# A change to a kernel

A Trainium2 kernel in Tile. Each change is traced through the code before it is run; then its result is given, and at the end why.

## The inputs

From the reference program:

~~~python
D_MODEL = 1024
BATCH = 1
SEQ = 128
DEPTH = 2
DEC_BATCH = 1
DEC_SEQ = 1024
PAST_LEN = 128
GRID_W = 64
HEAD_DIM = 64
A_HEADS = 8
A_KV_HEADS = 2
A_GROUP = A_HEADS // A_KV_HEADS
B_HEADS = 4
WINDOW = 128
BLOCK = 128
N_BAND = -(-WINDOW // BLOCK)
ROPE_BASE = 10000.0
ATT_SIZES = [A_HEADS * HEAD_DIM, A_KV_HEADS * HEAD_DIM, A_KV_HEADS * HEAD_DIM,
             B_HEADS * 2 * HEAD_DIM, B_HEADS * 2 * HEAD_DIM, B_HEADS * 2 * HEAD_DIM]
ATT_IN = sum(ATT_SIZES)
ATT_OUT = A_HEADS * HEAD_DIM + B_HEADS * 2 * HEAD_DIM
D_RNN = 1280
RNN_BLOCKS = 10
RNN_BW = D_RNN // RNN_BLOCKS
CONV_W = 4
CONV_LEFT = (CONV_W - 1) // 2
RGLRU_C = 8.0
D_FF = 4 * D_MODEL
N_ATT = (DEPTH + 1) // 2
N_REC = DEPTH // 2
EPS = 1e-6
SCALE = HEAD_DIM ** -0.5
NEG = -1e30
kernel_name = 'hybrid_diffusion_prefix_step'
F32 = jnp.float32
~~~

The reference program's inputs, by name, type and shape:

~~~text
x_prompt: float32 [1, 128, 1024]
x_sample: float32 [1, 1024, 1024]
cache_a_k: float32 [1, 1, 128, 2, 64]
cache_a_v: float32 [1, 1, 128, 2, 64]
cache_b_k: float32 [1, 1, 128, 4, 128]
cache_b_v: float32 [1, 1, 128, 4, 128]
state_fwd: float32 [1, 1, 1280]
state_bwd: float32 [1, 1, 1280]
c: float32 [1, 1024]
c_ctx: float32 [1024]
norm1: float32 [2, 1024]
norm2: float32 [2, 1024]
w_ada: float32 [2, 1024, 6144]
b_ada: float32 [2, 6144]
w_mlp1: float32 [2, 1024, 4096]
w_mlp2: float32 [2, 4096, 1024]
att_w_in: float32 [1, 1024, 2304]
att_w_out: float32 [1, 1024, 1024]
att_sink: float32 [1, 8]
att_lam_qk: float32 [1, 4, 64]
att_subln: float32 [1, 128]
rec_w_in: float32 [1, 1024, 2560]
rec_conv_w: float32 [1, 4, 1280]
rec_conv_b: float32 [1, 1280]
rec_w_a: float32 [1, 2, 10, 128, 128]
rec_b_a: float32 [1, 2, 1280]
rec_w_x: float32 [1, 2, 10, 128, 128]
rec_b_x: float32 [1, 2, 1280]
rec_lam: float32 [1, 2, 1280]
rec_w_out: float32 [1, 1280, 1024]
final_norm: float32 [1024]
~~~

## The kernel

This version passes the check below. Parts that the changes do not touch are left out, as marked.

~~~python
from contextlib import ExitStack
import concourse.bass as bass
import concourse.tile as tile
from concourse import bass_isa, mybir
from concourse._compat import with_exitstack
F32 = mybir.dt.float32
F16 = mybir.dt.float16
BF16 = mybir.dt.bfloat16
I32 = mybir.dt.int32
AF = mybir.ActivationFunctionType
ALU = mybir.AluOpType
AX = mybir.AxisListType.X
PSUM = bass.MemoryType.PSUM
DRAM = bass.MemoryType.DRAM
P = 128
D = 1024
KD = D // P
LAT = 1024
CTX = 128
NT = LAT + CTX
CH = ((0, 512), (512, 1024), (1024, 1152))
STREAM = (0, 0, 1)
BLKS = ((0, 1, 2, 3), (4, 5, 6, 7), (8,))
SEG = ((0, LAT), (LAT, NT))
NRB = 10
DRNN = NRB * P
DFF = 4096
EPS = 1e-6
# ... lines 29 to 34 stand in the diff
        self.ctx = ctx
        pool = self.pool = lambda n, b, **k: ctx.enter_context(tc.tile_pool(name=n, bufs=b, **k))
        self.c = pool("const", 1)
        self.sm = pool("small", 6)
        self.hk = pool("hk", 1)
        self.dram = pool("dram", 1, space=DRAM)
        self.acc = pool("acc", 1, space=PSUM)
        self.turn = 0
        self.loads = self.nc.sync
        self.pss = pool("pss", 1, space=PSUM)
# ... lines 45 to 49 left out
    def bank(self, i=None):
        if i is None:
            i = self.bturn = 1 - self.bturn
        return self.pss.tile([P, 512], F32, tag=f"bank{i}", name=f"bank{i}")
    def acct(self, i=None):
        if i is None:
            i = self.turn = 1 - self.turn
        return self.acc.tile([P, 1536], F32, tag=f"acc{i}", name=f"acc{i}")
    def pow2(self, q, mx, top):
        v = self.nc.vector
        qi = q.bitcast(I32)
        v.tensor_scalar(q[:, 0:1], mx, 1e-12, None, op0=ALU.max)
        v.tensor_scalar(qi[:, 0:1], qi[:, 0:1], 0x7F800000, None, op0=ALU.bitwise_and)
        v.tensor_scalar(qi[:, 0:1], qi[:, 0:1], -1.0, float((253 + top) << 23), op0=ALU.mult, op1=ALU.add)
        v.tensor_scalar(qi[:, 1:2], qi[:, 0:1], -1.0, float(254 << 23), op0=ALU.mult, op1=ALU.add)
    def absmax(self, out, src, nfree=None):
        t = self.small(2, "am")
        self.nc.vector.tensor_reduce(t[:, 0:1], src, axis=nfree or AX, op=ALU.max, apply_absolute_value=True)
        self.nc.gpsimd.partition_all_reduce(out, t[:, 0:1], channels=P, reduce_op=bass_isa.ReduceOp.absmax)
    def rsqrt_guess(self, y, v, n):
        self.nc.gpsimd.tensor_tensor(y, v, self.mhalf[:, :n], op=ALU.pow)
    def rsqrt_step(self, y, v, n):
        e = self.nc.vector
        b = self.sm.tile([P, 12], F32, tag="rsq", name="rsq")[:, :n]
        e.tensor_tensor(b, y, y, op=ALU.mult)
        e.scalar_tensor_tensor(b, b, -0.5, v, op0=ALU.mult, op1=ALU.mult)
        e.scalar_tensor_tensor(y, b, 1.5, y, op0=ALU.add, op1=ALU.mult)
# ... lines 77 to 79 left out
    def split(self, hi, lo, src, s=None, eng=None):
        nc = self.nc
        if s is None:
            nc.scalar.activation(hi, src, AF.Copy)
            (eng or nc.vector).tensor_tensor(lo, src, hi, op=ALU.subtract)
        else:
            nc.scalar.activation(hi, src, AF.Copy, scale=s)
            nc.vector.scalar_tensor_tensor(lo, src, s, hi, op0=ALU.mult, op1=ALU.subtract)
    def wset(self, pool, name, size, stg, pairs, **kw):
        self.stg, self.wp, self.wsize = pool("stg" + name, stg, **kw), pool("wp" + name, pairs, **kw), size
    def stage(self, ap, kt, m):
        st = self.stg.tile([P, self.wsize], F32, tag="st", name="st")
        v = st[:, :kt * m].rearrange("p (k m) -> p k m", k=kt)
        self.loads.dma_start(out=v, in_=ap)
        return st, v
    def load_w(self, ap, kt, m):
        st, _ = self.stage(ap, kt, m)
# ... lines 97 to 114 left out
    def gemm(self, out, ws, hs, chunks=CH):
# ... lines 116 to 118 left out
    def setup(self):
        nc, a = self.nc, self.a
        ctx, tc = self.ctx, self.tc
        self.ident = self.ctile(P, "ident")
# ... lines 123 to 131 left out
        with tc.tile_pool(name="rows", bufs=1) as rp:
# ... lines 133 to 139 left out
                o = self.ctile(r, name + "T")
# ... lines 141 to 163 left out
            self.sc = self.ctile([P, KD, 32], "sc")
# ... lines 165 to 170 left out
    def small_prep(self):
# ... lines 172 to 178 left out
        nc.scalar.activation(e, z, AF.Exp, scale=-1.0)
        v.tensor_scalar(s, e, 2.0, None, op0=ALU.add)
        v.reciprocal(s, s)
# ... lines 182 to 184 left out
        v.memset(acc, 2.0 / 17.0)
        for n in (15, 13, 11, 9, 7, 5, 3, 1):
            v.tensor_tensor(acc, acc, w, op=ALU.mult)
            v.tensor_scalar(acc, acc, 2.0 / n, None, op0=ALU.add)
        v.tensor_tensor(acc, acc, s, op=ALU.mult)
        v.tensor_scalar(z, lam, -1.0, 0.0, op0=ALU.mult, op1=ALU.max)
        v.tensor_tensor(acc, acc, z, op=ALU.add)
# ... lines 192 to 218 stand in the diff
        for c in range(2):
            nc.vector.tensor_tensor(m[:, :, :, c], src[:, :, :, c], b, op=ALU.add)
        yield
    def norm_params(self, l, which):
        nc = self.nc
        v = nc.vector
        o = 0 if which == 1 else 24
        shift, scale = self.mod[l][:, o:o + 8, :], self.mod[l][:, o + 8:o + 16, :]
        key = f"n{l}{which}"
        AB = self.ctile([P, 2, KD, 2], "AB" + key)
        z = self.ctile(8, "z" + key)
        A, B = AB[:, 0], AB[:, 1]
        g = self.norm[which, l].unsqueeze(2).to_broadcast([P, KD, 2])
        v.scalar_tensor_tensor(A, scale, 1.0, g, op0=ALU.add, op1=ALU.mult)
        v.tensor_copy(B, shift)
        t = self.small(4, "npm")
        v.tensor_reduce(t[:, 0:2], AB.rearrange("p a k s -> p a (k s)"), axis=AX, op=ALU.max, apply_absolute_value=True)
        nc.gpsimd.partition_all_reduce(t[:, 2:4], t[:, 0:2], channels=P, reduce_op=bass_isa.ReduceOp.absmax)
        v.tensor_scalar(z[:, 3:5], t[:, 2:4], 32.0, None, op0=ALU.mult)
        v.tensor_tensor(z[:, 5:6], z[:, 3:4], t[:, 3:4], op=ALU.add)
        v.tensor_tensor(z[:, 2:3], z[:, 3:4], z[:, 4:5], op=ALU.add)
        self.pow2(z, z[:, 5:6], 14)
# ... lines 241 to 266 left out
    def finish_chunk(self, X, sq, rst, c, m, tp):
# ... lines 268 to 277 left out
        if m == KD - 1:
# ... lines 279 to 283 left out
            nb = len(bl)
# ... lines 285 to 312 left out
    def mlp(self, l, X, np_, sq, rst, tp, hp):
# ... lines 314 to 316 left out
        A, B, z, gate = np_
        NG = DFF // 512
        def up(g):
# ... lines 320 to 337 left out
            def wk(c, m):
                hi, lo, _ = Ws[c]
# ... lines 340 to 378 left out
    def attention_in_order(self, es, np_):
        nc, a, tc = self.nc, self.a, self.tc
        v = nc.vector
        A, B, z, gate = np_
# ... lines 383 to 385 left out
        KW = NT + CTX
        pool = lambda n, b: es.enter_context(tc.tile_pool(name=n, bufs=b))
        one = pool("a1", 1)
        two = pool("a2", 2)
        cs_t = one.tile([P, 2, LAT], F32, tag="rope", name="rope")
        nc.sync.dma_start(out=cs_t, in_=a["consts"][:, 3 * P:3 * P + 2 * LAT].rearrange("p (a t) -> p a t", a=2))
        cos, sin = cs_t[:, 0], cs_t[:, 1]
        tmp = lambda: two.tile([P, KW], F32, tag="t", name="t", bufs=1)
        mk = tmp()[:, :2 * P].rearrange("p (a t) -> p a t", a=2)
        nc.sync.dma_start(out=mk, in_=a["consts"][:, P:3 * P].rearrange("p (a t) -> p a t", a=2))
        mkb = one.tile([P, 3, P], BF16, tag="mkb", name="mkb")
        v.tensor_copy(mkb[:, 0:2], mk)
        v.tensor_copy(mkb[:, 2], self.ident)
        lamt = tmp()[:, :384].rearrange("p (a e) -> p a e", a=6)
        nc.sync.dma_start(out=lamt[:, 0:4], in_=a["att_lam_qk"][0].partition_broadcast(P))
        sink = one.tile([P, 8], F32, tag="sink", name="sink")
        nc.sync.dma_start(out=sink, in_=a["att_sink"][0].partition_broadcast(P))
        lz = one.tile([P, 8], F32, tag="lz", name="lz")
        lp = lamt[:, 4:6]
        v.tensor_tensor(lp, lamt[:, 0:4:2], lamt[:, 1:4:2], op=ALU.mult)
        v.tensor_reduce(lz[:, 0:2], lp, axis=AX, op=ALU.add)
        nc.scalar.activation(lz[:, 0:2], lz[:, 0:2], AF.Exp)
# ... lines 408 to 419 stand in the diff
            nc.sync.dma_start(out=t[:, :w], in_=cap[n][:, c0:c0 + w])
            return t[:, :w]
        cm = one.tile([P, 8], F32, tag="cm", name="cm")
        for i, n in enumerate(("a_k", "b_k", "a_v", "b_v")):
            w = cap[n].shape[1]
            t = tmp()
            nc.sync.dma_start(out=t[:, :w], in_=cap[n])
            v.tensor_reduce(cm[:, i:i + 1], t[:, :w], axis=AX, op=ALU.max, apply_absolute_value=True)
        nc.gpsimd.partition_all_reduce(cm[:, 4:8], cm[:, 0:4], channels=P, reduce_op=bass_isa.ReduceOp.absmax)
        def bound(q, wq, mult, cache, top):
            v.tensor_scalar(q[:, 2:3], wq[:, 2:3], H2, 32.0 * mult, op0=ALU.mult, op1=ALU.mult)
            if cache is not None:
                v.tensor_tensor(q[:, 2:3], q[:, 2:3], cache, op=ALU.max)
            self.pow2(q[:, 0:2], q[:, 2:3], top)
            v.tensor_tensor(q[:, 2:3], invh, wq[:, 1:2], op=ALU.mult)
            v.tensor_tensor(q[:, 3:4], q[:, 2:3], q[:, 0:1], op=ALU.mult)
        nbv = self.o[5][0, 0].rearrange("t h d -> t (h d)")
        nbk = self.o[4][0, 0].rearrange("t h d -> t (h d)")
        nav = self.o[3][0, 0].rearrange("t h d -> t (h d)")
        nak = self.o[2][0, 0].rearrange("t h d -> t (h d)")
        oD = self.dram.tile([8, P, 2, NT], F16, tag="oD", name="oD")
# ... lines 441 to 489 stand in the diff
            nc.gpsimd.tensor_tensor(H[:, 1, :n], t[:, :n], H[:, 0, :n], op=ALU.subtract)
            yield
            yield
# ... lines 493 to 567 stand in the diff
                                    nc.tensor.matmul(ps[:, blk * P:(blk + 1) * P], self.h[kk][x][:, blk * P:(blk + 1) * P], W.v[y][:, kk, :],
# ... lines 569 to 597 stand in the diff
                    u.pieces, u.vbl, u.masks = [(0, 9 * P, P)], [9], []
                else:
                    b0, b1 = max(0, n - 1), min(7, n + 1)
                    u.pieces = [(0, 0, P), (P, P + b0 * P, (b1 - b0 + 1) * P)]
                    u.vbl = [0] + [1 + b for b in range(b0, b1 + 1)]
                    u.masks = ([(P, 0)] if n > 0 else []) + ([(P + (b1 - b0) * P, 1)] if n < 7 else [])
# ... lines 604 to 616 stand in the diff
                        for p in range(2):
# ... lines 618 to 671 stand in the diff
                u.nb = len(u.vbl)
# ... lines 673 to 805 stand in the diff
        v.tensor_copy(inv_o, oq[:, 4:5])
        return oD, inv_o
    def recurrent(self, np_):
        nc, a, tc = self.nc, self.a, self.tc
        v = nc.vector
        A, B, z, gate = np_
        w_in = a["rec_w_in"][0]
        invh = z[:, 1:2]
        yD = self.dram.tile([NRB, P, 2, NT], F16, tag="yD", name="yD")
        yq = self.ctile([P, NRB, 3], "yq")
        fin = self.ctile([P, 2, NRB], "fin")
        XW = NT + 6
        with ExitStack() as es:
            pool = lambda n, b: es.enter_context(tc.tile_pool(name=n, bufs=b))
            one = pool("r1", 1)
            two = pool("r2", 2)
            eps = one.tile([P, 1], F32, tag="lneps", name="lneps")
            v.memset(eps, 1e-18)
            def wk(W, m):
                hi, lo, _ = W
                return [(hi[:, k, m * P:(m + 1) * P], lo[:, k, m * P:(m + 1) * P]) for k in range(KD)]
            def xr_tile(n, ps, q, c):
                sc = self.small(1, "xsc")
                v.tensor_tensor(sc, invh, q[:, 1:2], op=ALU.mult)
# ... lines 830 to 845 left out
            def gates(n, xx):
# ... lines 847 to 850 left out
                T = []
# ... lines 852 to 888 left out
            def gate_tile(n, ps, q, hs):
                sc = self.small(1, "xsc")
# ... lines 891 to 902 left out
            def w_out_max(c):
                st, _ = self.stage(a["rec_w_out"][0][c * 256:(c + 1) * 256, :].rearrange("(k p) m -> p k m", p=P), 2, D)
# ... lines 905 to 936 left out
            pk = self.ctile([P, NRB + 2], "pk")
            for k in range(NRB):
                v.tensor_tensor(pk[:, k:k + 1], yq[:, k, 1:2], rw[:, k // 2, 1:2], op=ALU.mult)
            inv_c, cc = pk[:, NRB:NRB + 1], pk[:, NRB + 1:NRB + 2]
            v.tensor_reduce(inv_c, pk[:, 0:NRB], axis=AX, op=ALU.max)
            v.tensor_scalar(cc.bitcast(I32), inv_c.bitcast(I32), -1.0, float(254 << 23), op0=ALU.mult, op1=ALU.add)
            ws = self.ctile([P, NRB], "rws")
            v.tensor_scalar(ws, yq[:, :, 1], cc, None, op0=ALU.mult)
            for d in range(2):
                ps = self.bank()
                nc.tensor.transpose(ps[:NRB, :P], fin[:, d, :], self.ident)
                ft = one.tile([NRB, P], F32, tag=f"ft{d}", name=f"ft{d}")
                v.tensor_copy(ft, ps[:NRB, :P])
                nc.sync.dma_start(out=self.o[6 + d][0].rearrange("a (n p) -> (a n) p", p=P), in_=ft)
        return yD, ws, inv_c
    def run(self):
        nc, a, tc, ctx = self.nc, self.a, self.tc, self.ctx
        v = nc.vector
        self.setup()
# ... lines 956 to 962 stand in the diff
            for _ in self.ada(0, 0):
                pass
        self.stg, self.wp, self.wsize = wa_set
        np1 = self.norm_params(0, 1)
        self.h = self.new_h()
        with tc.tile_pool(name="xt", bufs=1) as xp, tc.tile_pool(name="xu", bufs=3) as tp:
            X = xp.tile([P, KD, NT], F32, tag="X", name="X")
            ss = self.ctile(9, "ss0")
            for c in range(3):
                for blk in BLKS[c]:
                    xt = xp.tile([P, D], F32, tag="xt", name="xt", bufs=6)
                    src = a["x_prompt"][0] if blk == 8 else a["x_sample"][0, blk * P:(blk + 1) * P, :]
                    nc.sync.dma_start(out=xt, in_=src)
                    jk = tp.tile([P, D], F32, tag="jk", name="jk", bufs=2)
                    nc.scalar.activation(jk, xt, AF.Square, accum_out=ss[:, blk:blk + 1])
                    ps = self.acct()
                    for k in range(KD):
                        nc.tensor.transpose(ps[:, k * P:(k + 1) * P], xt[:, k * P:(k + 1) * P], self.ident)
                    dst = X[:, :, blk * P:(blk + 1) * P]
                    srcv = ps[:, :D].rearrange("p (k t) -> p k t", k=KD)
                    nc.scalar.activation(dst[:, 0:4], srcv[:, 0:4], AF.Copy)
                    v.tensor_copy(dst[:, 4:8], srcv[:, 4:8])
                b0, nb = BLKS[c][0], len(BLKS[c])
                vv = self.small(4, "var")
# ... lines 987 to 991 left out
        self.ada_todo = [(0, 1), (0, 2), (1, 0), (1, 1), (1, 2)]
        oD, inv_o = self.attention(np1)
        np2 = self.norm_params(0, 2)
        xD2 = self.dram.tile([KD, P, NT], F32, tag="xD2", name="xD2")
        def spilled(pool, dr):
            def get(m):
                t = pool.tile([P, NT], F32, tag="xk", name="xk")
                nc.sync.dma_start(out=t, in_=dr[m])
                return t
# ... lines 1001 to 1016 left out
        with tc.tile_pool(name="X0", bufs=1, side="right") as xp, tc.tile_pool(name="u0", bufs=3, side="right") as tp:
# ... lines 1018 to 1020 left out
            with tc.tile_pool(name="xk0", bufs=4) as kp:
# ... lines 1022 to 1031 left out
            self.wset(lambda n, b, **k: wm.enter_context(tc.tile_pool(name=n, bufs=b, **k)), "m", 2048, 2, 4)
# ... lines 1033 to 1038 left out
            with tc.tile_pool(name="mlp0", bufs=2) as mp, tc.tile_pool(name="hid0", bufs=9) as hp:
# ... lines 1040 to 1046 left out
        with tc.tile_pool(name="X1", bufs=1) as xp, tc.tile_pool(name="u1", bufs=3) as tp:
# ... lines 1048 to 1050 left out
            with tc.tile_pool(name="xk1", bufs=4) as kp, tc.tile_pool(name="y1", bufs=1) as yp:
# ... lines 1052 to 1069 left out
            with tc.tile_pool(name="mlp1", bufs=2) as mp, tc.tile_pool(name="hid1", bufs=9) as hp:
                self.mlp(1, X, np4, sq, rst5, Two(mp, tp), hp)
            with tc.tile_pool(name="fin", bufs=3) as fp:
# ... lines 1073 to 1080 left out
                        ot = fp.tile([P, D], F32, tag="of", name="of")
# ... lines 1082 to 1089 left out
    def load(self):
        self.st, _ = self.net.stage(self.ap, KD, P)
    def peak(self):
        n = self.net
        self.q = n.sm.tile([P, 3], F32, tag="wq", name="wq", bufs=8)
        n.absmax(self.q[:, 2:3], self.st[:, :D])
# ... lines 1096 to 1108 left out
        self.t, self.rest = t, rest
    def tile(self, *args, **kw):
        return (self.t if kw.get("tag") == "t" else self.rest).tile(*args, **kw)
# ... lines 1112 to 1122 left out
    ident = np.eye(P, dtype=np.float32)
# ... lines 1124 to 1129 left out
    cos = np.empty((P, LAT), np.float32)
    sin = np.empty((P, LAT), np.float32)
    for p in range(P):
        ax, half, f = (p % 64) // 32, (p % 32) // 16, p % 16
        ang = (pos[ax] * inv[f]).astype(np.float32).astype(np.float64)
        cos[p] = np.cos(ang)
        sin[p] = np.sin(ang) * (1 if half else -1)
# ... lines 1137 to 1153 left out
~~~

## The check

Each version is built for the chip and then run in the instruction-level simulator with its race detector on. The run must end, and the outputs must be finite and agree with the reference within bounds. A version can fail by a data race, a semaphore race, a deadlock, NaN or inf, wrong values, a read of memory that it has not written, or a refusal by the build. The simulator fills memory that was never written with NaN and refuses most reads of bytes that still belong to an earlier tile. Tile gives a tile its slot at its first write; tiles of one tag take their slots in the order in which the code first writes them, while other ready work may be reordered; a deadlock over slots is found when the kernel is built.

## Change 1, to the kernel above

~~~diff
--- before.py
+++ after.py
@@ -29,6 +29,7 @@
 SCALE = 64 ** -0.5
 LAM_INIT = 0.2
 WCH = 2048
+LN2_14 = 14 * 0.6931471805599453
 class Net:
     def __init__(self, ctx, tc, a, outs):
         self.tc, self.nc, self.a, self.o = tc, tc.nc, a, outs
@@ -192,27 +193,35 @@
         v.tensor_scalar(out[:, 0], acc, 8.0, None, op0=ALU.mult)
         v.tensor_scalar(out[:, 1], acc, -8.0, None, op0=ALU.mult)
         return out
-    def ada(self, l, third, bank=None):
+    def ada(self, l, third, bank=None, stage=None):
         nc = self.nc
         w = self.a["w_ada"][l]
-        n = self.wsize // 1024 * 1024
+        n = 1024 if stage else self.wsize
         per = n // 512
+        stage = stage or (lambda: self.stg.tile([P, self.wsize], F32, tag="st", name="st"))
         ps = None
-        for k in range(KD):
-            st = []
-            for f in range(0, 2048, n):
-                st.append(self.stage(w[k * P:(k + 1) * P, third * 2048 + f:third * 2048 + f + n].rearrange("p (a m) -> p a m", a=1), 1, n)[0])
+        last = None
+        for i in range(KD * 2048 // n + 1):
+            now, last = last, None
+            if i < KD * 2048 // n:
+                k, f = divmod(i * n, 2048)
+                st = stage()
+                self.loads.dma_start(out=st, in_=w[k * P:(k + 1) * P, third * 2048 + f:third * 2048 + f + n])
+                last = k, f // 512, st
+            if now:
+                ps = ps or self.bank(bank)
+                k, g0, st = now
+                for g in range(per):
+                    nc.tensor.matmul(ps[32 * (g0 + g):32 * (g0 + g) + 32, :], self.sc[:, k, :], st[:, 512 * g:512 * g + 512],
+                                     start=k == 0, stop=k == KD - 1, tile_position=(0, 32 * (g0 + g)))
             yield
-            ps = ps or self.bank(bank)
-            for g in range(4):
-                nc.tensor.matmul(ps[32 * g:32 * g + 32, :], self.sc[:, k, :], st[g // per][:, 512 * (g % per):512 * (g % per) + 512],
-                                 start=k == 0, stop=k == KD - 1, tile_position=(0, 32 * g))
-        t = self.stg.tile([P, self.wsize], F32, tag="st", name="st")[:, :512]
+        t = stage()[:, :512]
         nc.scalar.activation(t, ps, AF.Copy)
         yield
         tr = self.bank(bank)
         for s in range(4):
             nc.tensor.transpose(tr[:, s * P:(s + 1) * P], t[:, s * P:(s + 1) * P], self.ident)
+        yield
         m = self.mod[l][:, 16 * third:16 * third + 16, :].rearrange("p (g s) c -> p g s c", s=4)
         src = tr.rearrange("p (s g z) -> p g s z", s=4, g=4)
         b = self.bada[l][:, 16 * third:16 * third + 16].rearrange("p (g s) -> p g s", s=4)
@@ -408,12 +417,11 @@
         v.tensor_tensor(lz[:, 2:3], lz[:, 0:1], lz[:, 1:2], op=ALU.subtract)
         v.tensor_scalar(lz[:, 2:3], lz[:, 2:3], LAM_INIT, None, op0=ALU.add)
         nc.scalar.activation(lz[:, 3:4], lz[:, 2:3], AF.Abs)
-        v.tensor_scalar(lz[:, 3:4], lz[:, 3:4], 1.0, None, op0=ALU.add)
-        self.pow2(lz[:, 4:6], lz[:, 3:4], 14)
-        lw = one.tile([P, 2], F32, tag="lw", name="lw")
-        v.tensor_copy(lw[:, 0:1], lz[:, 4:5])
-        v.tensor_scalar(lw[:, 1:2], lz[:, 2:3], lz[:, 4:5], -1.0, op0=ALU.mult, op1=ALU.mult)
-        inv_sw = lz[:, 5:6]
+        v.tensor_scalar(lz[:, 3:4], lz[:, 3:4], float(NT), 1.0, op0=ALU.mult, op1=ALU.add)
+        nc.scalar.activation(lz[:, 3:4], lz[:, 3:4], AF.Ln)
+        v.tensor_scalar(lz[:, 3:4], lz[:, 3:4], -1.0, LN2_14, op0=ALU.mult, op1=ALU.add)
+        v.tensor_scalar(lz[:, 4:5], lz[:, 2:3], -1.0, None, op0=ALU.mult)
+        ln_c, neg_lam = lz[:, 3:4], lz[:, 4:5]
         cap = {n: a["cache_" + n][0, 0].rearrange("t h d -> t (h d)") for n in ("a_k", "b_k", "a_v", "b_v")}
         def cached(n, c0, w):
             t = two.tile([P, P], F32, tag="ck", name="ck")
@@ -441,49 +449,81 @@
         oq = one.tile([P, 8], F32, tag="oq", name="oq")
         res = {}
         col = {"va": 640, "ka": 512, "qa": 0, "vb": 1792, "kb": 1280, "qb": 768}
-        todo = [("ka", 0), ("va", 0), ("qa", 0), ("vb", 0), ("kb", 0), ("qb", 0)]
-        for h in range(1, 4):
-            todo += [("kb", h), ("qb", h), ("qa", h), ("vb", h)]
+        todo = [("ka", 0), ("va", 0), ("qa", 0)]
+        for h in range(4):
+            todo += [("kb", h), ("qb", h)] + ([("qa", h + 1)] if h < 3 else []) + [("vb", h)]
         chunks = [self.chunk(w_in, col[k] + P * h) for k, h in todo]
-        prepared = {}
         def prep(i):
             ch = chunks[i]
-            yield
+            kind, h = todo[i]
             ch.peak()
             yield
             yield
             ch.bits()
+            q = res["q", kind, h] = one.tile([P, 4], F32, tag=f"q{kind}{h}", name=f"q{kind}{h}")
+            cmx = {"ka": cm[:, 4:5], "kb": cm[:, 5:6], "va": cm[:, 6:7], "vb": cm[:, 7:8]}.get(kind)
+            bound(q, ch.q, 1.0 if kind[0] == "v" else 2.0, cmx, 15)
+            if kind[0] == "q":
+                s = res["cs", kind, h] = one.tile([P, 1], F32, tag=f"cs{kind}{h}", name=f"cs{kind}{h}")
+                kq = res["q", "k" + kind[1], 0 if kind == "qa" else h]
+                v.tensor_scalar(s, q[:, 1:2], kq[:, 1:2], SCALE, op0=ALU.mult, op1=ALU.mult)
             yield
             ch.high()
             yield
             ch.low()
             yield
-        post = []
-        def rope(t, lat, sl):
-            t2 = two.tile([P, 512], F32, tag="t2", name="t2", bufs=1)
-            l2 = lat[:, sl]
-            v.stream_shuffle(t2, l2, mask=[(i + 16) % 32 for i in range(32)])
-            nc.gpsimd.tensor_tensor(l2, l2, cos[:, sl], op=ALU.mult)
-            nc.gpsimd.tensor_tensor(t2, t2, sin[:, sl], op=ALU.mult)
-            nc.gpsimd.tensor_tensor(l2, l2, t2, op=ALU.add)
-        def parts(n, t, key, q, out, cn, c0, pool_, tag, bufs, done):
-            off = CTX if key else 0
+        def tail(i, ps):
+            kind, h = todo[i]
+            q = res["q", kind, h]
+            c = P * h
+            if kind[0] == "v":
+                V = (one if kind == "va" else two).tile([P, 2, 10, P], F16, tag=kind, name=kind)
+                f = lambda p: V[:, p, 1:10].rearrange("p b n -> p (b n)")
+                nc.scalar.activation(f(0), ps[:, :NT], AF.Copy, scale=q[:, 3:4])
+                v.scalar_tensor_tensor(f(1), ps[:, :NT], q[:, 3:4], f(0), op0=ALU.mult, op1=ALU.subtract)
+                t = two.tile([P, P], F32, tag="vo", name="vo", bufs=1)
+                nc.scalar.activation(t, ps[:, LAT:NT], AF.Copy, scale=q[:, 2:3])
+                nc.sync.dma_start(out=nav if kind == "va" else nbv[:, c:c + P], in_=t)
+                ch = cached(kind[1] + "_v", c, P)
+                res[kind, h] = V
+                yield
+                yield
+                self.split(V[:, 0, 0], V[:, 1, 0], ch, q[:, 0:1])
+                if kind == "va":
+                    self.absmax(oq[:, 0:1], self.subln)
+                    v.tensor_scalar(oq[:, 0:1], oq[:, 0:1], 128 ** 0.5 * (1.0 - LAM_INIT) * 1.01, None, op0=ALU.mult)
+                    v.tensor_scalar(oq[:, 1:2], q[:, 1:2], 32768.0, None, op0=ALU.mult)
+                    v.tensor_tensor(oq[:, 2:3], oq[:, 0:1], oq[:, 1:2], op=ALU.max)
+                    self.pow2(oq[:, 3:5], oq[:, 2:3], 14)
+                    v.tensor_tensor(oq[:, 5:6], q[:, 1:2], oq[:, 3:4], op=ALU.mult)
+                    v.tensor_scalar(oq[:, 6:7], self.subln, oq[:, 3:4], 1.0 - LAM_INIT, op0=ALU.mult, op1=ALU.mult)
+                yield
+                return
+            key = kind[0] == "k"
+            off, n = (CTX, KW) if key else (0, NT)
+            t = tmp()
+            nc.scalar.activation(t[:, off:off + NT], ps[:, :NT], AF.Copy, scale=q[:, 3:4])
+            if key:
+                ckt = cached(kind[1] + "_k", c, P)
+            yield
             lat = t[:, off:off + LAT]
+            for half in range(2):
+                sl = slice(512 * half, 512 * half + 512)
+                l2 = lat[:, sl]
+                t2 = two.tile([P, 512], F32, tag="t2", name="t2", bufs=1)
+                v.stream_shuffle(t2, l2, mask=[(i + 16) % 32 for i in range(32)])
+                nc.gpsimd.tensor_tensor(l2, l2, cos[:, sl], op=ALU.mult)
+                nc.gpsimd.tensor_tensor(t2, t2, sin[:, sl], op=ALU.mult)
+                nc.gpsimd.tensor_tensor(l2, l2, t2, op=ALU.add)
+                yield key and half == 1
             if key:
-                ckt = cached(cn, c0, P)
-            yield
-            rope(t, lat, slice(0, 512))
-            yield
-            rope(t, lat, slice(512, 1024))
-            if key:
-                ps = self.bank(0)
-                nc.tensor.transpose(ps[:, 0:P], ckt, self.ident)
-                nc.tensor.transpose(ps[:, P:2 * P], t[:, KW - CTX:KW], self.ident)
-                nc.scalar.activation(t[:, 0:CTX], ps[:, 0:P], AF.Copy, scale=q[:, 0:1])
+                pk = self.bank(0)
+                nc.tensor.transpose(pk[:, 0:P], ckt, self.ident)
+                nc.tensor.transpose(pk[:, P:2 * P], t[:, KW - CTX:KW], self.ident)
+                nc.scalar.activation(t[:, 0:CTX], pk[:, 0:P], AF.Copy, scale=q[:, 0:1])
                 o = two.tile([P, P], F32, tag="ko", name="ko", bufs=1)
-                nc.scalar.activation(o, ps[:, P:2 * P], AF.Copy, scale=q[:, 1:2])
-                nc.sync.dma_start(out=out, in_=o)
-            yield
+                nc.scalar.activation(o, pk[:, P:2 * P], AF.Copy, scale=q[:, 1:2])
+                nc.sync.dma_start(out=nak if kind == "ka" else nbk[:, c:c + P], in_=o)
             yield
             H = two.tile([P, 2, KW], F16, tag="HL", name="HL", bufs=1)
             nc.scalar.activation(H[:, 0, :n], t[:, :n], AF.Copy)
@@ -493,75 +533,32 @@
             r = []
             for x in range(2):
                 rows = slice(64 * x, 64 * x + 64)
-                T = pool_.tile([P, 2 if key else 1, n], F16, tag=f"{tag}{x}", name=f"{tag}{x}", bufs=bufs)
+                T = (one if kind == "ka" else two).tile([P, 2 if key else 1, n], F16, tag=f"{kind}{x}", name=f"{kind}{x}")
                 for p in range(2):
                     nc.sync.dma_start(out=T[64 * p:64 * p + 64, :, :], in_=H[rows, :, :n] if key else H[rows, p:p + 1, :n])
                 r.append(T)
-            done(r)
-        def tail(i, ps, q):
-            kind, h = todo[i]
-            if kind[0] == "v":
-                V = (one if kind == "va" else two).tile([P, 2, 10, P], F16, tag=kind, name=kind)
-                f = lambda p: V[:, p, 1:10].rearrange("p b n -> p (b n)")
-                ch = cached(kind[1] + "_v", P * h, P)
-                nc.scalar.activation(f(0), ps[:, :NT], AF.Copy, scale=q[:, 3:4])
-                t = two.tile([P, P], F32, tag="vo", name="vo", bufs=1)
-                nc.scalar.activation(t, ps[:, LAT:NT], AF.Copy, scale=q[:, 2:3])
-                nc.sync.dma_start(out=nav if kind == "va" else nbv[:, P * h:P * h + P], in_=t)
-                v.scalar_tensor_tensor(f(1), ps[:, :NT], q[:, 3:4], f(0), op0=ALU.mult, op1=ALU.subtract)
-                res[kind, h] = V
-                yield
-                self.split(V[:, 0, 0], V[:, 1, 0], ch, q[:, 0:1])
-                if kind == "va":
-                    self.absmax(oq[:, 0:1], self.subln)
-                    v.tensor_scalar(oq[:, 0:1], oq[:, 0:1], 128 ** 0.5 * (1.0 - LAM_INIT) * 1.01, None, op0=ALU.mult)
-                    v.tensor_scalar(oq[:, 1:2], q[:, 1:2], 32768.0, None, op0=ALU.mult)
-                    v.tensor_tensor(oq[:, 2:3], oq[:, 0:1], oq[:, 1:2], op=ALU.max)
-                    self.pow2(oq[:, 3:5], oq[:, 2:3], 14)
-                    v.tensor_scalar(oq[:, 5:6], q[:, 1:2], oq[:, 3:4], 2.0 ** -14, op0=ALU.mult, op1=ALU.mult)
-                    v.tensor_scalar(oq[:, 6:7], self.subln, oq[:, 3:4], 1.0 - LAM_INIT, op0=ALU.mult, op1=ALU.mult)
-                else:
-                    ivo = one.tile([P, 1], F32, tag=f"ivo{h}", name=f"ivo{h}")
-                    v.tensor_tensor(ivo, inv_sw, q[:, 1:2], op=ALU.mult)
-                    res["ivo", h] = ivo
-            else:
-                key = kind[0] == "k"
-                off = CTX if key else 0
-                t = tmp()
-                nc.scalar.activation(t[:, off:off + NT], ps[:, :NT], AF.Copy, scale=q[:, 3:4])
-                if not key:
-                    s = one.tile([P, 1], F32, tag=f"cs{kind}{h}", name=f"cs{kind}{h}")
-                    kq = res["q", "k" + kind[1], 0 if kind == "qa" else h]
-                    v.tensor_scalar(s, q[:, 1:2], kq[:, 1:2], SCALE, op0=ALU.mult, op1=ALU.mult)
-                    res["cs", kind, h] = s
-                def done(r):
-                    res[kind, h] = r
-                out = None if not key else nak if kind == "ka" else nbk[:, P * h:P * h + P]
-                yield from parts(KW if key else NT, t, key, q, out, kind[1] + "_k", P * h,
-                                 one if kind == "ka" else two, kind, 1 if kind == "ka" else 2, done)
-        parts_due = []
-        def parts_now():
-            while parts_due:
-                next(parts_due.pop(0), None)
+            res[kind, h] = r
+            yield
+        work = {"prep": iter(()), "tail": iter(()), "bank": False}
+        def piece(bank=True):
+            if bank or not work["bank"]:
+                work["bank"] = next(work["tail"], None)
+            next(work["prep"], None)
+        def finish(w):
+            for _ in work[w]:
+                pass
         def projections():
-            for i in range(2):
-                chunks[i].load()
-            for _ in prep(0):
-                pass
-            rest = None
+            chunks[0].load()
+            work["prep"] = prep(0)
             for i, (kind, h) in enumerate(todo):
+                finish("prep")
                 W = chunks[i]
-                nxt = prep(i + 1) if i + 1 < len(chunks) else iter(())
-                q = one.tile([P, 4], F32, tag=f"q{kind}{h}", name=f"q{kind}{h}")
-                res["q", kind, h] = q
-                isv = kind[0] == "v"
-                cmx = {"ka": cm[:, 4:5], "kb": cm[:, 5:6], "va": cm[:, 6:7], "vb": cm[:, 7:8]}.get(kind)
-                bound(q, W.q, 1.0 if isv else 2.0, cmx, 15)
+                if i + 1 < len(chunks):
+                    chunks[i + 1].load()
+                    work["prep"] = prep(i + 1)
                 ps = self.acct(1)
                 for k in range(KD):
-                    if k == 6 and i + 2 < len(chunks):
-                        chunks[i + 2].load()
-                    if isv:
+                    if kind[0] == "v":
                         for blk in ((0, 1), (2,), (3,), (4,), (5,), (6,), (7,), (8,))[k]:
                             for kk in range(KD):
                                 for p, (x, y) in enumerate(((0, 0), (1, 0), (0, 1))):
@@ -569,29 +566,43 @@
                                                      start=kk == 0 and p == 0, stop=kk == KD - 1 and p == 2)
                     else:
                         self.mm(ps, (W.v[0][:, k], W.v[1][:, k]), self.h[k], CH, k == 0, k == KD - 1)
-                    parts_due.append(nxt)
-                    if rest:
-                        parts_due.append(rest)
+                    if k == KD - 1:
+                        finish("tail")
+                        work["tail"] = tail(i, ps)
+                        next(work["tail"])
                     yield
-                parts_now()
-                for _ in nxt:
-                    pass
-                if rest:
-                    for _ in rest:
-                        pass
-                rest = tail(i, ps, q)
-                next(rest)
-            for _ in rest:
-                yield
-        def otile():
-            return two.tile([P, 2, 512], F16, tag="ot", name="ot", bufs=2)
-        def stile():
-            return two.tile([P, 2 * NT], F32, tag="S", name="S", bufs=3)
+            finish("tail")
         def transposed(W, nb):
-            WT = two.tile([P, 18, P], F16, tag="WT", name="WT")
+            WT = two.tile([P, 18, P], F16, tag="WT", name="WT", bufs=3)
             nc.sync.dma_start_transpose(out=WT[:, :nb, :], in_=W)
             return WT
-        class UnitA:
+        def hi_lo(S, n):
+            W = two.tile([P, 2 * NT], F16, tag="W", name="W")[:, :2 * n]
+            nc.scalar.activation(W[:, :n], S, AF.Copy)
+            nc.gpsimd.tensor_tensor(W[:, n:], S, W[:, :n], op=ALU.subtract)
+            return transposed(W, 2 * n // P)
+        class Unit:
+            def otile(u):
+                k = "Ot" + u.kind
+                if u.n % 2 == 0:
+                    res[k] = two.tile([P, 2, P], F32, tag=k, name=k)
+                u.Ot = res[k]
+                return u.Ot[:, u.n % 2]
+            def last(u):
+                return u.n % 2 == 1 or u.n == 8
+            def turn(u):
+                nb = u.n % 2 + 1
+                u.pt = self.bank(0)
+                for i in range(nb):
+                    nc.tensor.transpose(u.pt[:, i * P:(i + 1) * P], u.Ot[:, i], self.ident)
+            def keep(u, row, s):
+                nb = u.n % 2 + 1
+                w, c = nb * P, (u.n + 1) * P
+                ot = two.tile([P, 2, 2 * P], F16, tag="ot", name="ot")
+                self.split(ot[:, 0, :w], ot[:, 1, :w], u.pt[:, :w], s)
+                nc.sync.dma_start(out=oD[row, :, :, c - w:c], in_=ot[:, :, :w])
+        class UnitA(Unit):
+            kind = "A"
             def __init__(u, j, n):
                 u.j, u.n, u.g = j, n, j // 2
                 if n == 8:
@@ -604,13 +615,10 @@
                 u.nb = len(u.vbl)
                 u.nk = u.nb * P
             def scores(u):
-                j, n, nk = u.j, u.n, u.nk
-                K, Q = res["ka", 0][u.g], res["qa", j]
-                u.S = stile()[:, :2 * nk].rearrange("p (x n) -> p x n", x=2)
-                u.st = st = two.tile([P, 8], F32, tag="stA", name="stA", bufs=4)
-                ps = self.acct(0)
+                K, Q = res["ka", 0][u.g], res["qa", u.j]
+                u.ps = ps = self.acct(0)
                 for x in range(2):
-                    q = Q[x][:, 0, n * P:(n + 1) * P]
+                    q = Q[x][:, 0, u.n * P:(u.n + 1) * P]
                     o0 = 512 * x
                     for i, (d0, s0, w) in enumerate(u.pieces):
                         ms = u.masks if i == len(u.pieces) - 1 else []
@@ -618,54 +626,40 @@
                             nc.tensor.matmul(ps[:, o0 + d0:o0 + d0 + w], q, K[:, p, s0:s0 + w], start=p == 0, stop=p == 1 and not ms)
                         for mi, (d, which) in enumerate(ms):
                             nc.tensor.matmul(ps[:, o0 + d:o0 + d + P], mkb[:, 2], mkb[:, which], start=False, stop=mi == len(ms) - 1)
-                u.ps = ps
             def peak(u):
-                j, nk, st, ps, css = u.j, u.nk, u.st, u.ps, res["cs", "qa", u.j]
+                j, nk = u.j, u.nk
+                u.S = two.tile([P, 1024], F32, tag="SA", name="SA", bufs=1)[:, :2 * nk].rearrange("p (x n) -> p x n", x=2)
+                u.st = st = two.tile([P, 8], F32, tag="stA", name="stA", bufs=5)
                 for x in range(2):
-                    v.tensor_scalar(u.S[:, x], ps[:, 512 * x:512 * x + nk], css, sink[:, 2 * j + x:2 * j + x + 1],
+                    v.tensor_scalar(u.S[:, x], u.ps[:, 512 * x:512 * x + nk], res["cs", "qa", j], sink[:, 2 * j + x:2 * j + x + 1],
                                     op0=ALU.mult, op1=ALU.max, accum_out=st[:, x:x + 1])
-                v.tensor_scalar(st[:, 2:4], st[:, 0:2], -1.0, None, op0=ALU.mult)
-                v.tensor_tensor(st[:, 4:6], sink[:, 2 * j:2 * j + 2], st[:, 0:2], op=ALU.subtract)
+                v.tensor_scalar(st[:, 2:4], st[:, 0:2], -1.0, LN2_14, op0=ALU.mult, op1=ALU.add)
+                v.tensor_tensor(st[:, 4:6], sink[:, 2 * j:2 * j + 2], st[:, 2:4], op=ALU.add)
             def exps(u):
                 st = u.st
-                nc.scalar.activation(st[:, 4:6], st[:, 4:6], AF.Exp)
                 for x in range(2):
                     nc.scalar.activation(u.S[:, x], u.S[:, x], AF.Exp, bias=st[:, 2 + x:3 + x], accum_out=st[:, 6 + x:7 + x])
+                nc.scalar.activation(st[:, 4:6], st[:, 4:6], AF.Exp)
+            def weights(u):
+                u.WT = hi_lo(u.S.rearrange("p x n -> p (x n)"), 2 * u.nk)
             def norm(u):
                 st = u.st
                 v.tensor_tensor(st[:, 4:6], st[:, 4:6], st[:, 6:8], op=ALU.add)
-                v.tensor_scalar(st[:, 4:6], st[:, 4:6], 2.0 ** -14, None, op0=ALU.mult)
                 v.reciprocal(st[:, 4:6], st[:, 4:6])
-            def weights(u):
-                st, nk, S = u.st, u.nk, u.S
-                W = two.tile([P, 2 * NT], F16, tag="W", name="W")[:, :4 * nk]
-                for x in range(2):
-                    nc.scalar.activation(S[:, x], S[:, x], AF.Copy, scale=st[:, 4 + x:5 + x])
-                flat = S.rearrange("p x n -> p (x n)")
-                nc.scalar.activation(W[:, :2 * nk], flat, AF.Copy)
-                nc.gpsimd.tensor_tensor(W[:, 2 * nk:], flat, W[:, :2 * nk], op=ALU.subtract)
-                u.WT = transposed(W, 4 * u.nb)
             def out(u):
                 nb, g, V = u.nb, u.g, res["va", 0]
-                po = res["po"] = self.bank(0)
-                for i, vb in enumerate(u.vbl):
-                    for p, (wv, vv) in enumerate(((0, 0), (1, 0), (0, 1))):
-                        for x in range(2):
-                            nc.tensor.matmul(po[64 * x:64 * x + 64, :P], V[:, vv, vb, 64 * g:64 * g + 64], u.WT[:, (wv * 2 + x) * nb + i, :],
-                                             start=i == 0 and p == 0, stop=i == nb - 1 and p == 2, tile_position=(0, 64 * x))
-                u.po = po
+                u.po = res["po"] = self.bank(0)
+                for x in range(2):
+                    for i, vb in enumerate(u.vbl):
+                        for p, (wv, vv) in enumerate(((0, 0), (1, 0), (0, 1))):
+                            nc.tensor.matmul(u.po[:, 64 * x:64 * x + 64], u.WT[:, (wv * 2 + x) * nb + i, :], V[:, vv, vb, 64 * g:64 * g + 64],
+                                             start=i == 0 and p == 0, stop=i == nb - 1 and p == 2)
             def store(u):
-                po = u.po
-                gi = min(u.n // 4, 2)
-                if u.n % 4 == 0:
-                    res["ota"] = otile()
-                ot = res["ota"]
-                oc = P * (u.n % 4)
-                self.split(ot[:, 0, oc:oc + P], ot[:, 1, oc:oc + P], po[:, :P], oq[:, 5:6])
-                if u.n in (3, 7, 8):
-                    a0, b0 = CH[gi]
-                    nc.sync.dma_start(out=oD[u.j, :, :, a0:b0], in_=ot[:, :, :b0 - a0])
-        class UnitB:
+                ot = u.otile()
+                for x in range(2):
+                    nc.scalar.activation(ot[:, 64 * x:64 * x + 64], u.po[:, 64 * x:64 * x + 64], AF.Copy, scale=u.st[:, 4 + x:5 + x])
+        class UnitB(Unit):
+            kind = "B"
             def __init__(u, h, n):
                 u.h, u.n = h, n
                 u.k0, u.nk, u.vbl = (9 * P, P, [9]) if n == 8 else (0, NT, list(range(9)))
@@ -673,133 +667,138 @@
             def scores(u, x):
                 h, n, nk, k0 = u.h, u.n, u.nk, u.k0
                 Q, K = res["qb", h], res["kb", h]
-                if x == 0:
-                    u.S = stile()[:, :2 * nk].rearrange("p (x n) -> p x n", x=2)
-                    u.st = two.tile([P, 8], F32, tag="stB", name="stB", bufs=4)
                 u.ps = ps = self.acct(0)
                 for p in range(2):
                     for a0, b0 in CH:
                         b0 = min(b0, nk)
                         if a0 < b0:
                             nc.tensor.matmul(ps[:, a0:b0], Q[x][:, 0, n * P:(n + 1) * P], K[x][:, p, k0 + a0:k0 + b0], start=p == 0, stop=p == 1)
+            def peak(u, x):
+                if x == 0:
+                    u.S = two.tile([P, 2 * NT], F32, tag="S", name="S")[:, :2 * u.nk].rearrange("p (x n) -> p x n", x=2)
+                    u.st = two.tile([P, 10], F32, tag="stB", name="stB", bufs=5)
+                st = u.st
+                v.tensor_scalar(u.S[:, x], u.ps[:, :u.nk], res["cs", "qb", u.h], None, op0=ALU.mult, op1=ALU.max, accum_out=st[:, x:x + 1])
+                if x == 0:
+                    v.tensor_scalar(st[:, 2:3], st[:, 0:1], -1.0, ln_c, op0=ALU.mult, op1=ALU.add)
+                else:
+                    v.tensor_scalar(st[:, 3:4], st[:, 1:2], -1.0, None, op0=ALU.mult)
             def exps(u, x):
-                st, S = u.st, u.S
-                v.tensor_scalar(S[:, x], u.ps[:, :u.nk], res["cs", "qb", u.h], None, op0=ALU.mult, op1=ALU.max, accum_out=st[:, x:x + 1])
-                v.tensor_scalar(st[:, 2 + x:3 + x], st[:, x:x + 1], -1.0, None, op0=ALU.mult)
-                nc.scalar.activation(S[:, x], S[:, x], AF.Exp, bias=st[:, 2 + x:3 + x], accum_out=st[:, 4 + x:5 + x])
-            def mid(u):
+                nc.scalar.activation(u.S[:, x], u.S[:, x], AF.Exp, bias=u.st[:, 2 + x:3 + x], accum_out=u.st[:, 4 + x:5 + x])
+            def combine(u):
+                S, st = u.S, u.st
+                v.reciprocal(st[:, 6:7], st[:, 5:6])
+                v.scalar_tensor_tensor(st[:, 7:8], st[:, 6:7], st[:, 4:5], neg_lam, op0=ALU.mult, op1=ALU.mult)
+                v.scalar_tensor_tensor(S[:, 0], S[:, 1], st[:, 7:8], S[:, 0], op0=ALU.mult, op1=ALU.add)
+            def weights(u):
+                u.WT = hi_lo(u.S[:, 0], u.nk)
+            def norm(u):
                 st = u.st
-                v.reciprocal(st[:, 6:8], st[:, 4:6])
-                v.tensor_tensor(st[:, 6:8], st[:, 6:8], lw, op=ALU.mult)
-                nc.gpsimd.tensor_scalar(u.S[:, 1], u.S[:, 1], st[:, 7:8], 1.0, op0=ALU.mult, op1=ALU.mult)
-            def weights(u):
-                S, nk = u.S, u.nk
-                v.scalar_tensor_tensor(S[:, 0], S[:, 0], u.st[:, 6:7], S[:, 1], op0=ALU.mult, op1=ALU.add)
-                W = two.tile([P, 2 * NT], F16, tag="W", name="W")[:, :2 * nk]
-                nc.scalar.activation(W[:, :nk], S[:, 0], AF.Copy)
-                nc.gpsimd.tensor_tensor(W[:, nk:], S[:, 0], W[:, :nk], op=ALU.subtract)
-                u.WT = transposed(W, 2 * u.nb)
+                v.reciprocal(st[:, 8:9], st[:, 4:5])
+                v.tensor_tensor(st[:, 8:9], st[:, 8:9], res["q", "vb", u.h][:, 1:2], op=ALU.mult)
             def out(u):
-                nb, V, i = u.nb, res["vb", u.h], u.n % 4
-                po = res["po"][:, P:2 * P]
+                nb, V = u.nb, res["vb", u.h]
+                u.po = (res["po"] if res["po"] is not None else self.bank(0))[:, P:2 * P]
                 for bi, vb in enumerate(u.vbl):
                     for p, (wv, vv) in enumerate(((0, 0), (1, 0), (0, 1))):
-                        nc.tensor.matmul(po[:, :P], u.WT[:, wv * nb + bi, :], V[:, vv, vb, :], start=bi == 0 and p == 0, stop=bi == nb - 1 and p == 2)
-                u.po = po
+                        nc.tensor.matmul(u.po, u.WT[:, wv * nb + bi, :], V[:, vv, vb, :], start=bi == 0 and p == 0, stop=bi == nb - 1 and p == 2)
             def store(u):
-                i, po = u.n % 4, u.po
+                i = u.n % 2
+                ot = u.otile()
                 if i == 0:
-                    res["Ot"] = two.tile([P, 4, P], F32, tag="Ot", name="Ot", bufs=2)
                     res["ss"] = two.tile([P, 12], F32, tag="ss", name="ss")
-                Ot, ss = res["Ot"], res["ss"]
-                nc.scalar.activation(Ot[:, i], po[:, :P], AF.Copy, scale=res["ivo", u.h])
+                u.ss = res["ss"]
+                nc.scalar.activation(ot, u.po, AF.Copy, scale=u.st[:, 8:9])
                 jk = two.tile([P, P], F32, tag="jk", name="jk", bufs=1)
-                nc.scalar.activation(jk, Ot[:, i], AF.Square, accum_out=ss[:, i:i + 1])
-            def last(u):
-                return u.n in (3, 7, 8)
+                nc.scalar.activation(jk, ot, AF.Square, accum_out=u.ss[:, i:i + 1])
             def norm0(u):
-                u.cnt = nb = u.n % 4 + 1
-                u.Ot, u.ss = res["Ot"], res["ss"]
+                nb = u.n % 2 + 1
                 v.tensor_scalar(u.ss[:, 4:4 + nb], u.ss[:, 0:nb], 1.0 / P, EPS, op0=ALU.mult, op1=ALU.add)
                 self.rsqrt_guess(u.ss[:, 8:8 + nb], u.ss[:, 4:4 + nb], nb)
             def norm1(u):
-                nb, Ot, ss = u.cnt, u.Ot, u.ss
-                self.rsqrt_step(ss[:, 8:8 + nb], ss[:, 4:4 + nb], nb)
+                nb = u.n % 2 + 1
+                self.rsqrt_step(u.ss[:, 8:8 + nb], u.ss[:, 4:4 + nb], nb)
                 for i in range(nb):
-                    v.tensor_scalar(Ot[:, i], Ot[:, i], ss[:, 8 + i:9 + i], None, op0=ALU.mult)
-            def norm2(u):
-                nb, Ot = u.cnt, u.Ot
-                pt = self.bank(0)
-                for i in range(nb):
-                    nc.tensor.transpose(pt[:, i * P:(i + 1) * P], Ot[:, i], self.ident)
-                a0, b0 = CH[u.n // 4]
-                ot = otile()
-                self.split(ot[:, 0, :b0 - a0], ot[:, 1, :b0 - a0], pt[:, :nb * P], oq[:, 6:7])
-                nc.sync.dma_start(out=oD[4 + u.h, :, :, a0:b0], in_=ot[:, :, :b0 - a0])
+                    v.tensor_scalar(u.Ot[:, i], u.Ot[:, i], u.ss[:, 8 + i:9 + i], None, op0=ALU.mult)
         pr = projections()
-        for _ in range(7 * KD):
+        for _ in range(3 * KD):
             next(pr)
-            parts_now()
-        us = [(UnitA(h, n), UnitB(h, n)) for h in range(4) for n in range(9)]
-        ada = (x for t in self.ada_todo for x in self.ada(*t, bank=1))
-        hold = {}
+            piece()
+        finish("tail")
+        ua = [UnitA(j, n) for j in range(4) for n in range(9)]
+        ub = [UnitB(h, n) for h in range(4) for n in range(9)]
+        sa = lambda: one.tile([P, 1024], F32, tag="sa", name="sa", bufs=2)
+        ada = (x for t in self.ada_todo for x in self.ada(*t, bank=1, stage=sa))
+        done = [0]
+        NSL = len(todo) * KD - 3 * KD
         def slices(p, i):
-            lead, per = divmod(p, 9)
-            if lead >= 3:
-                return
-            want = 32 * (4 * per + i + 1) // 34
-            while hold.get(lead, 0) < min(want, 32):
-                hold[lead] = hold.get(lead, 0) + 1
-                next(pr, None)
-        N = len(us)
-        unit = lambda i, x: us[i][x] if 0 <= i < N else None
-        for p in range(N + 4):
-            a0, a1, a2 = (unit(p - i, 0) for i in range(3))
-            b0, b1, b2, b3 = (unit(p - i, 1) for i in range(4))
-            if p == 27:
-                for _ in pr:
-                    parts_now()
-                parts_now()
+            lead, per = divmod(p + 9, 9)
+            target = min(32 * lead + -(-32 * (3 * per + i + 1) // 26), 32 * (lead + 1)) if lead < 3 else NSL if p >= 27 else \
+                min(96 + -(-24 * (3 * per + i + 1) // 26), NSL)
+            while done[0] < target:
+                done[0] += 1
+                if next(pr, 0) == 0:
+                    break
+            piece(i != 1)
+            if p % 9 == 8 and i == 2:
+                finish("tail")
+        def adas(p, i):
+            for _ in range(2 if p >= 27 else 1 if i == 0 and p >= 0 else 0):
+                next(ada, None)
+        get = lambda us, i: us[i] if 0 <= i < len(us) else None
+        for p in range(-9, 36 + 4):
+            a0, a1, a2, a3 = (get(ua, p + 9 - i) for i in range(4))
+            b0, b1, b2, b3 = (get(ub, p - i) for i in range(4))
+            res["po"] = None
             if b0:
                 b0.scores(0)
-            if a1:
-                a1.norm()
-                a1.weights()
-            if b0:
-                b0.exps(0)
-            slices(p, 0)
-            if a2:
-                a2.out()
             if b1:
                 b1.weights()
             if b0:
+                b0.peak(0)
+                b0.exps(0)
+            slices(p, 0)
+            adas(p, 0)
+            if a2:
+                a2.out()
+                a2.norm()
+            if a1:
+                a1.weights()
+            if b0:
                 b0.scores(1)
+                b0.peak(1)
+            if b2:
+                b2.norm()
+            if b0:
                 b0.exps(1)
             slices(p, 1)
+            adas(p, 1)
             if b2:
                 b2.out()
+            if a2:
+                a2.store()
             if a0:
                 a0.scores()
                 a0.peak()
-            if b0:
-                b0.mid()
-            if a2:
-                a2.store()
+            if b2:
+                b2.store()
+            if a0:
+                a0.exps()
             if b3 and b3.last():
                 b3.norm1()
-            if b2:
-                b2.store()
-            parts_now()
-            if a0:
-                a0.exps()
+            if a3 and a3.last():
+                a3.turn()
             slices(p, 2)
-            slices(p, 3)
+            adas(p, 2)
+            if a3 and a3.last():
+                a3.keep(a3.j, oq[:, 5:6])
+            if b0:
+                b0.combine()
             if b3 and b3.last():
-                b3.norm2()
+                b3.turn()
+                b3.keep(4 + b3.h, oq[:, 6:7])
             if b2 and b2.last():
                 b2.norm0()
-            next(ada, None)
-            parts_now()
         for _ in ada:
             pass
         inv_o = self.ctile(1, "inv_o")
@@ -956,7 +955,7 @@
         xD = self.dram.tile([KD, P, NT], F32, tag="xD", name="xD")
         rst = self.rstd_cols("a")
         wa = ExitStack()
-        self.wset(lambda n, b, **k: wa.enter_context(tc.tile_pool(name=n, bufs=b, **k)), "a", 1024, 3, 2)
+        self.wset(lambda n, b, **k: wa.enter_context(tc.tile_pool(name=n, bufs=b, **k)), "a", 1024, 2, 2)
         wa_set = self.stg, self.wp, self.wsize
         with ExitStack() as es:
             self.wset(lambda n, b, **k: es.enter_context(tc.tile_pool(name=n, bufs=b, **k)), "0", 2048, 4, 1)
~~~

### Trace

1. Hunks in order.
   - `LN2_14` is a new constant.
   - `ada` takes an optional `stage`, loads one step ahead, and has one more `yield`.
   - The `lz` column work now gives `ln_c` and `neg_lam`; `lw` and `inv_sw` go.
   - `todo` is reordered. `prep` now also computes the bounds and `cs`. `parts` and `rope` are folded into `tail`, and `piece`/`finish` drive the work.
   - `Unit` is a new base class. `WT` gets 3 slots, `S` 2, and `SA` 1; `OtA`, `OtB` and `ot` are two queries wide.
   - The A output is now [query, dim].
   - The unit loop runs p = -9..39. A `sa` tag (2 slots) feeds `ada`. Staging set "a" goes from 3 to 2.

2. `ada` with `stage=sa`: n = 1024, per = 2, i = 0..16.
   - i=0 loads (k=0, f=0). i=1 loads (0, 1024) and multiplies load 0 into quadrants 0 and 1. i=16 loads nothing and multiplies load 15 (k=7, g0=2) into quadrants 2 and 3.
   - Can two slots jam? Load i needs the slot of load i-2, whose matmuls stand in trip i-1. `t` takes load 14's slot, used up at i=15. No jam.
   - `start=k == 0` occurs once per quadrant. The Trainium skill's PSUM page puts the zero region at bank × quadrant, so the four groups do not clear each other.
   - `ada(0, 0)` runs under set "0" (wsize 2048): 8 loads, per = 4, and `st` is exactly [P, 2048]. Shapes match.

3. Projection order: 18 chunks, so NSL = 144 - 24 = 120.
   - The first 24 `next(pr)` cover ka, va and qa0, and `finish("tail")` sets `res["qa", 0]`. At p=-9 `ua[0]` reads ka and qa0: present.
   - Lead 0 (p=-9..-1): the target reaches 32 at 3·per+i+1 = 26, i.e. p=-1, i=1. `finish("tail")` follows at i=2. So kb0, qb0, qa1 and vb0 exist before p=0, where `ub[0]` and `ua[9]` (j=1) read kb0, qb0 and qa1.
   - Lead 2 ends at p=17 with vb2; qa3, needed at p=18, comes before it. Lead 3 reaches 96+24 = 120 at p=26, i=0, and its tail ends at i=2; kb3 is read at p=27.
   - `next(pr, 0) == 0` compares None with 0 and does not break early.

4. Names moved into `prep`: `res["q", kind, h]` is made after `ch.bits()`. `cs` for qb reads `res["q", "kb", h]`, whose chunk precedes; for qa it reads ka, the first chunk. `finish("prep")` runs before that chunk's matmuls, hence before `tail` reads `q`. Written in time.

5. Staging with 2 slots: `chunks[i + 1].load()` comes after chunk i's prep ended, so chunk i-1's slot is free. The weight pair for i+1 replaces pair i-1, whose matmuls are behind. Later users of set "a" are in left-out lines.

6. `two` tags with 2 slots: kb2 is written in p=9..17, after `UnitB(0, 8).scores` at p=8. qa2 is written in p=0..8, after `UnitA(0, 8)` at p=-1. vb2 is started at p=17, after vb0's last read at p=10. All released.

7. Bank 0: `po` is written by `a2.out`, then `b2.out`, then read by both stores. Can a key tail's `pk` fall between?
   - `piece(i != 1)` skips that step when `work["bank"]` is true. `finish("tail")` inside `next(pr)` at i=1 has no such guard, and at i=2 `pk` may fall between `a3.turn` and `a3.keep`.
   - Is that a cycle? `pk` would wait for release of `po` or `pt`. That release needs `b2.out`, the stores, or `a3.keep`, and these read WT, vb of the current head, `Ot` and `oq`, nothing made from `pk`. Other ready work may pass the blocked transpose, so the wait ends.
   - The tail has about six pieces per chunk and reaches its bank step on the third, so the unguarded case should be rare anyway.

8. Unit slots.
   - `WT`: at p, `b1.weights` makes the third live tile beside A(p-2) and B(p-2). `a2.out` frees one before `a1.weights`. Three suffice.
   - `S`: B(p-1) is read by `b1.weights` before `b0.peak(0)`, and there are two slots. `SA`: `a1.weights` reads before `a0.peak` writes.
   - `OtB`: n=8 stands alone; the next head's n=0 takes the slot of n=6,7, turned one p before. Closed.

9. A arithmetic: `bias` is ln 2^14 - max, so weights reach 2^14 (16384, inside fp16) and the accumulated sums carry 2^14.
   - `st[:, 4:6]` becomes exp(sink - max + ln 2^14), the same factor. `a2.norm` inverts the total, so `store` is free of it, and `oq[:, 5:6]` loses its 2^-14 accordingly.
   - Layout: W is [hi x0, hi x1, lo x0, lo x1], and the index `(wv * 2 + x) * nb + i` matches. lhsT is [key, query] and rhs [key, 64], so the result is [query, 64]. `turn` transposes to [dim, query], as oD had it.
   - In `out`, x=0 finishes before x=1's `start` clears the bits. Bits are cleared, not data, and no x=0 matmul follows. The B group later likewise finds A complete.

10. B arithmetic: c = 2^14/(1+1152|λ|), `st4` = c·Z0, `st5` = Z1.
    - `combine` gives c(e0 - λ(Z0/Z1)e1). Dividing by `st4` gives e0/Z0 - λe1/Z1.
    - Size: Z0 ≤ 1152 and Z1 ≥ 1, so the magnitude stays ≤ 2^14. No fp16 overflow.
    - `st8` adds vb's inverse scale, replacing `ivo`. `st` has 10 columns and 0..8 are used.
    - For p ≥ 29 `a2` is None and `res["po"]` was reset, so `b2.out` takes a fresh bank. Nothing is unset.

11. `keep`: n=1 gives columns 0:256, n=7 gives 768:1024, n=8 gives 1024:1152; `ot` holds 256. All of oD is covered. The last B unit (35) is kept at p=38, inside the range.

12. Space per partition: `stg` -4096, `S` -9216, `ot` -2048, `WT` +4608, `SA` +4096, `sa` +8192, which is about +1.5 KiB with small tiles aside. The total cannot be formed from the printed lines.

13. Operands: `tensor_scalar` with an immediate and a [P,1] `ln_c`, and PSUM sources on ScalarE and VectorE only. GpSimd gets only SBUF (`S`, `W`, `t2` among them). Legal as far as printed.

14. Weighing: no fault was followed to a failure. Remaining doubts are the space total and bank 0's order. The riskiest new access is `pk = self.bank(0)` amid `po`/`pt`, closed because `a3.keep` and `b2.out` read nothing derived from `pk`, and eased by `piece(i != 1)`. The forecast is that the version passes.

Verdict before the run: it passes the check (chance of passing: 77 in 100).

### Result

The version deadlocked.

~~~text
DeadlockException: Deadlock detected!
Tile bank0_2592 (needed by I-2593, InstMatmult from kernel.py::521) is waiting for a slot of tag 'bank0' (without tag= or offset=, a tile's tag is its name) of pool 'pss' (bufs=1); all of that tag's slots are held by bank0_2572.
If the tiles on a line above must be live at the same time, raise bufs= for their tag or give some of them another tag.
  line 1149, in kernel: with tile.TileContext(nc) as tc:
~~~

## Trying a fix

Counted from the hunk header, line 521 is the first `pk` transpose in `tail`. The one `bank0` slot is held by bank0_2572, likely `pt` of `a3.turn()`. kb1 reaches its last matmul step at p=1, i=2; the halves of its rope follow there and at p=2, i=0; i=1 is skipped. So `pk` comes in `slices(2, 2)`, while `a3` is `ua[8]`, turned but not kept. One transpose and two projection steps (likely nine matmuls each) fill 2573 to 2591. `keep`, which frees `pt`, stands behind `pk` and its ScalarE copies. No data cycle shows; this code order likely jams the schedule. The change set `turn` ahead of `slices(p, 2)`. The change tried is to put `turn` and `keep` together, as B's are; kb2 meets the same order at p=11.

~~~diff
--- before.py
+++ after.py
@@ -787,9 +787,8 @@
             if b3 and b3.last():
                 b3.norm1()
-            if a3 and a3.last():
-                a3.turn()
             slices(p, 2)
             adas(p, 2)
             if a3 and a3.last():
+                a3.turn()
                 a3.keep(a3.j, oq[:, 5:6])
             if b0:
~~~

With `turn` beside `keep`, every `pt` is read before another `bank0` tile is asked for, and `pk` at i=2 finds `po` already stored. The guard on i=1 keeps `pk` out of the `po` span, and each key tail passes `pk` well before the next `finish`. No tile or byte is added, and `OtA` still has its two slots. What remains is a fault that the deadlock hid: the staging and `sa` slots. Chance of passing: 80 in 100.

The patched version passed the check.

The run confirms that the printed order around `a3.turn()` was the fault: keeping `turn` and `keep` together clears the deadlock, and no second fault shows. It does not show why the scheduler left `keep` behind `pk`; the nine matmuls per step were a guess at the left-out `mm`, and the patched version was not run on a chip. The patch cures the fault for the check. It gives up the projection work written between A's transpose and its `keep`; no other printed place needs mending.

## Why change 1 failed

A tag with one slot must not be asked for a new tile between its holder's first write and its last read in code order, unless that read is sure to be scheduled first. The limit of one slot comes from `self.pss = pool("pss", 1, space=PSUM)`; that this order jams this kernel's build comes from the runs, since the patch changed only that order and the printed lines show no data path from `pk` to `keep`.

Before the change, `norm2` took its bank, transposed and split with no piece of a tail in between, and the unit loop called `parts_now()` only outside the span from `a2.out()` to `b2.store()`.

On a chip. The build stops while the instructions are being ordered, so no program exists and nothing reaches a chip.

The trace in hindsight. Step 7 went wrong. It found the very place, "`pk` may fall between `a3.turn` and `a3.keep`", then closed it with "Other ready work may pass the blocked transpose, so the wait ends". That other ready work may be reordered does not promise that the later `keep` will be scheduled to free the slot. The step also called the case "rare", where the printed targets make it certain at p=2. The guard `piece(i != 1)` holds `pk` back at i=1 and so moves it into the unguarded window at i=2 instead of easing it. Step 14 repeated the false closure. The other worry in step 7, `finish("tail")` inside `next(pr)`, does not meet this `pk`: the tail has passed its bank step by then, and the patched version passed with that call untouched.

To carry over. When generator pieces are interleaved with a tile in a one-slot tag, count which piece lands between that tile's first write and its last read in code order; a new tile of the tag there should not be excused by a hoped-for reordering.
